# A change to a kernel

A Trainium2 kernel in raw Bass. Each change is traced through the code before it is run; then its result is given, and at the end why.

## The inputs

From the reference program:

~~~python
D_MODEL = 1024
BATCH = 1
SEQ = 128
DEPTH = 2
DEC_BATCH = 1
DEC_SEQ = 512
PAST_LEN = 128
GRID_W = 64
N_HEADS = 16
N_KV_HEADS = 4
HEAD_DIM = D_MODEL // N_HEADS
Q_W = N_HEADS * HEAD_DIM
KV_W = N_KV_HEADS * HEAD_DIM
AXIS_DIM = HEAD_DIM // 2
ROPE_THETA = 10000.0
Q_BLOCK = 128
D_CONV = D_MODEL // 2
CONV_K = 31
N_EXPERTS = 16
N_GROUPS = 4
EXPERTS_PER_GROUP = N_EXPERTS // N_GROUPS
TOP_K = 2
D_EXPERT = D_MODEL // 4
IN_W = Q_W + 2 * KV_W + 2 * D_CONV + 2 * D_MODEL
EPS = 1e-6
kernel_name = "hybrid_prefix_diffusion_gqa_conformer_moe_step"
_drawn_inputs = setup_inputs
def setup_inputs(seed: int = 0) -> dict:
    key = jax.random.key(seed)
    ks = jax.random.split(key, 32)
    f32 = jnp.float32
    def nrm(k, shape, scale):
        return jax.random.normal(k, shape, f32) * scale
    D = D_MODEL
    return {
        'x_prompt': nrm(ks[0], (BATCH, SEQ, D), 1.0),
        'x_sample': nrm(ks[1], (DEC_BATCH, DEC_SEQ, D), 1.0),
        'cache_k': nrm(ks[2], (DEC_BATCH, DEPTH, PAST_LEN, N_KV_HEADS, HEAD_DIM), 1.0),
        'cache_v': nrm(ks[3], (DEC_BATCH, DEPTH, PAST_LEN, N_KV_HEADS, HEAD_DIM), 1.0),
        'c': nrm(ks[4], (DEC_BATCH, D), 1.0),
        'c_ctx': nrm(ks[5], (D,), 1.0),
        'norm1_g': 1.0 + nrm(ks[6], (DEPTH, D), 0.02),
        'w_ada': nrm(ks[7], (DEPTH, D, 6 * D), 0.5 * D ** -0.5),
        'b_ada': nrm(ks[8], (DEPTH, 6 * D), 0.02),
        'w_in': nrm(ks[9], (DEPTH, D, IN_W), D ** -0.5),
        'q_norm_g': 1.0 + nrm(ks[10], (DEPTH, HEAD_DIM), 0.02),
        'k_norm_g': 1.0 + nrm(ks[11], (DEPTH, HEAD_DIM), 0.02),
        'w_attn_o': nrm(ks[12], (DEPTH, Q_W, D), Q_W ** -0.5),
        'conv_w': nrm(ks[13], (DEPTH, CONV_K, D_CONV), CONV_K ** -0.5),
        'conv_b': nrm(ks[14], (DEPTH, D_CONV), 0.02),
        'conv_ln_g': 1.0 + nrm(ks[15], (DEPTH, D_CONV), 0.02),
        'conv_ln_b': nrm(ks[16], (DEPTH, D_CONV), 0.02),
        'w_conv_o': nrm(ks[17], (DEPTH, D_CONV, D), D_CONV ** -0.5),
        'w_out': nrm(ks[18], (DEPTH, D, D), D ** -0.5),
        'norm2_g': 1.0 + nrm(ks[19], (DEPTH, D), 0.02),
        'w_router': nrm(ks[20], (D, N_EXPERTS), D ** -0.5),
        'router_bias': nrm(ks[21], (N_EXPERTS,), 0.01),
        'w_gate': nrm(ks[22], (DEPTH, N_EXPERTS, D, D_EXPERT), D ** -0.5),
        'w_up': nrm(ks[23], (DEPTH, N_EXPERTS, D, D_EXPERT), D ** -0.5),
        'w_down': nrm(ks[24], (DEPTH, N_EXPERTS, D_EXPERT, D), D_EXPERT ** -0.5),
        'final_norm_g': 1.0 + nrm(ks[25], (D,), 0.02),
    }
def setup_inputs(seed=0):
    import zlib
    import numpy as np
    out = dict(_drawn_inputs(seed))
    spreads = {}
    factors = {'cache_k': 3.371,
     'cache_v': 2.797,
     'q_norm_g': 3.439,
     'conv_ln_g': 3.364,
     'conv_ln_b': 6.157,
     'final_norm_g': 2.795}
    for name, (base, spread) in spreads.items():
        noise = np.random.default_rng([zlib.crc32(name.encode()), seed]).standard_normal(out[name].shape)
        drawn = base * np.exp(spread * noise) if base else spread * noise
        out[name] = __import__('jax').numpy.asarray(drawn.astype(out[name].dtype))
    for name, factor in factors.items():
        out[name] = (out[name] * factor).astype(out[name].dtype)
    return out
~~~

## The kernel

This version passes the check below. Parts that the changes do not touch are left out, as marked.

~~~python
import itertools
from contextlib import ExitStack
import numpy as np
import concourse.bass as bass
from concourse import mybir
F32, F32R = mybir.dt.float32, mybir.dt.float32r
U32, I32 = mybir.dt.uint32, mybir.dt.int32
ALU, ACT, AX = mybir.AluOpType, mybir.ActivationFunctionType, mybir.AxisListType
P = 128
D = 1024
DEPTH = 2
KC = D // P
LT, NT = 4, 5
NLAT, NTOK = LT * P, NT * P
# ... lines 15 to 18 left out
DC, CCH = 512, 4
TAPS, PAD = 31, 15
NE, NG, EPG, DE = 16, 4, 4, 256
EPS = 1e-6
UNIT = 2048
CW = PAD + NLAT + PAD + PAD + P + PAD
CO = CW - 2 * PAD
# ... lines 26 to 33 left out
N_QKV, N_GLU, N_ADA, N_GATE, N_CO, N_OUT = 6, 4, 24, 16, 4, 4
U_QKV = 0
U_GLU = U_QKV + N_QKV
U_ADA = U_GLU + N_GLU
U_GATE = U_ADA + N_ADA
U_CO = U_GATE + N_GATE
U_OUT = U_CO + N_CO
U_MOE = U_OUT + N_OUT
# ... lines 42 to 47 left out
MODW = 4 * 512
NJ = MODW // 512
MOD_ORDER = (1, 2, 0)
ADA_HEADS = N_ADA // 2
class Ledger:
# ... lines 53 to 55 left out
        self.count = {"before": {}, "layer": {}, "after": {}}
# ... lines 57 to 61 left out
        self.count[self.section][sem] = n
# ... lines 63 to 69 left out
                sem, section, _ = self.events["drained", name]
                n[section, b] = n.get((section, b), 0) + 1
                self.events["drained", name] = (sem, section, n[section, b])
    def value(self, event, l, previous):
        event = self.known.alias.get(event, event)
        sem, section, n = self.known.events[event]
        before = self.known.count["before"].get(sem, 0)
        per = self.known.count["layer"].get(sem, 0)
# ... lines 78 to 88 left out
        self.led, self.sems, self.l, self.steps = ledger, sems, None, 0
    def at(self, *event, previous=False):
        if self.led.known is None:
            return self.sems("uncounted"), 1
        sem, value = self.led.value(event, self.l, previous)
        return self.sems(sem), value
    def up(self, sem, *event, by=1):
        self.led.raised(sem, event or None, by)
        return self.sems(sem), by
# ... lines 98 to 100 left out
    def bank(self, name):
        return self.led.banks.get(name, 0) if self.led.known is None else self.led.known.banks[name]
    def filled(self, name):
        return self.up(f"psum_full{self.bank(name)}", "filled", name)
    def drained(self, name):
        return self.up(f"psum_drained{self.bank(name)}", "drained", name)
# ... lines 107 to 110 left out
def _build(nc, io, out, ledger, ctx):
    semd = {}
    def sems(name):
        if name not in semd:
            semd[name] = ctx.enter_context(nc.semaphore(name))
        return semd[name]
    base = (nc.sbuf_base + 63) // 64 * 64
    KB = 1024
    R_RAW = base
    R_W = R_RAW + 16 * KB
    R_Q = R_W + 32 * KB
    R_U = R_Q + 20 * KB
    R_A = R_U + 40 * KB
    R_G = R_A + 73 * KB
    R_C = R_G + 11 * KB
    top = [R_C]
    def at(name, shape, dt, offset):
        return nc.alloc_sbuf_tensor_at(name, shape, dt, offset=offset)
    def const(name, shape, dt=F32):
        n = int(np.prod(shape[1:])) * 4
        t = at(name, shape, dt, top[0])
        top[0] += (n + 31) // 32 * 32
        assert top[0] <= nc.sbuf_usable_end, name
        return t
    raw = at("raw", [P, 2, UNIT], F32, R_RAW)
    raw_x = [at(f"raw_x{i}", [P, UNIT], F32, R_A + (68 + 8 * i) * KB) for i in range(2)]
    w_hi = at("w_hi", [P, 2, UNIT], F32R, R_W)
    w_lo = at("w_lo", [P, 2, UNIT], F32R, R_W + 16 * KB)
# ... lines 139 to 147 left out
    k_hi = at("k_hi", [P, NKV, 6 * P], F32R, R_A)
    k_lo = at("k_lo", [P, NKV, 6 * P], F32R, R_A + 12 * KB)
    v_hl = at("v_hl", [P, 6, NKV, 2 * DH], F32R, R_A + 24 * KB)
    q_sts = [at("q_st0", [P, 2, NLAT], F32R, R_A + 36 * KB), at("q_st1", [P, 2, NLAT], F32R, R_W + 12 * KB)]
    q_cx = at("q_cx", [P, NH, P], F32R, R_W)
    cpt_hi = at("cpt_hi", [P, GQ * P], F32R, R_W + 8 * KB)
    cpt_lo = at("cpt_lo", [P, GQ * P], F32R, R_W + 10 * KB)
    ctxp = at("ctxp", [P, GQ, P], F32, R_W + 16 * KB)
    cosb = at("cosb", [DH, GQ * P], F32, R_W + 18 * KB)
    probs = at("probs", [P, 2, LT, NTOK], F32, R_A + 41 * KB)
    pt_hi = at("pt_hi", [P, 3, NLAT], F32R, R_A + 61 * KB)
    pt_lo = at("pt_lo", [P, 3, NLAT], F32R, R_A + 67 * KB)
    kr = at("kr", [P, 6, KVW], F32, R_A + 41 * KB)
    vr = at("vr", [P, 6, KVW], F32, R_A + 47 * KB)
    sq = at("sq", [P, D], F32, R_A + 61 * KB)
    rot = at("rot", [P, D], F32, R_A + 65 * KB)
    glu = at("glu", [P, CCH, CW], F32, R_G)
    sgb = at("sgb", [P, 2, NTOK], F32, R_A + 53 * KB)
# ... lines 166 to 172 stand in the diff
    cn = at("cn", [P, NT, DC], F32, R_G)
    c_hi = at("c_hi", [P, CCH, NTOK], F32R, R_U)
    c_lo = at("c_lo", [P, CCH, NTOK], F32R, R_U + 10 * KB)
    c_f = at("c_f", [P, 2, NTOK], F32, R_U + 30 * KB)
    m_hi = at("m_hi", [P, KC, NTOK], F32R, R_A)
    m_lo = at("m_lo", [P, KC, NTOK], F32R, R_A + 20 * KB)
# ... lines 179 to 182 left out
    a2_row = at("a2_row", [P, 2, D], F32, R_A + 40 * KB)
    b2_row = at("b2_row", [P, 2, D], F32, R_A + 48 * KB)
    n2_row = at("n2_row", [P, D], F32, R_A + 56 * KB)
    u2 = at("u2", [P, NT, D], F32, R_U)
    ha_t = at("ha_t", [P, 2, KC, P], F32, R_U + 28 * KB)
    e0_gu = at("e0_gu", [P, 2, KC, DE], F32, R_A + 8 * KB)
    e0_dn = at("e0_dn", [P, 2, D], F32, R_A + 40 * KB)
# ... lines 190 to 209 left out
    late = [R_W + 16 * KB]
# ... lines 211 to 216 left out
    ident = const("ident", [P, P])
    ones = const("ones", [P, P])
    tri = const("tri", [P, P])
    cs = const("cs", [P, KC, 32])
    craw = const("craw", [P, 2, KC])
    cosr = const("cosr", [P, LT, DH])
    sinr = const("sinr", [P, LT, DH])
    rq = at("rq", [P, 2, LT, DH], F32, R_A + 69 * KB)
    rk = at("rk", [P, 2, LT, DH], F32, R_A + 71 * KB)
    gq = const("gq", [P, 2, DH])
# ... lines 227 to 233 stand in the diff
    lnb = const("lnb", [P, CCH])
    ssq = const("ssq", [P, 8])
    std = const("std", [P, 8])
    rstd = const("rstd", [P, 8])
    hss = const("hss", [P, NT, NH + NKV])
    hrs = const("hrs", [P, NT, NH + NKV])
    nmax = const("nmax", [P, 2, LT])
    rsum = const("rsum", [P, 2, 2, LT])
    cmax = const("cmax", [P, GQ])
    csum = const("csum", [P, GQ])
    bst = const("bst", [P, NT, 6])
    bag = const("bag", [P, NT, 2])
    adab = at("adab", [P, 2, 512], F32, R_W + 24 * KB)
    mrow = at("mrow", [P, 2, 512], F32, R_W + 28 * KB)
    osb_at = top[0]
    osb = const("osb", [DH, NLAT])
# ... lines 250 to 278 left out
    tbase = const("tbase", [P, 1])
# ... lines 280 to 292 left out
    tab_u = routed("tab_u", [P, 2, MAXT + 1], U32)
    tab_w = routed("tab_w", [P, MAXT])
    csum5 = routed("csum5", [P, NE])
# ... lines 296 to 301 stand in the diff
    mod_d = dram("mod_d", (2, 6 * D))
    h_d = dram("h_d", (NTOK, D))
    ha_d = dram("ha_d", (NTOK, D))
# ... lines 305 to 312 left out
        def take(self, name, bank=None):
# ... lines 314 to 319 left out
    def ALIAS(event, of):
        ledger.alias[event] = of
# ... lines 322 to 329 left out
    def w_of(n, hi):
        if n in (U_QKV + 2, U_QKV + 3):
            return (wx_lo, wx_hi)[hi][:, n % 2, :]
        return (w_lo, w_hi)[hi][:, n % 2, :]
    def gate_units(b):
        return U_GATE + 2 * b, U_GATE + 2 * b + 1
    block = ctx.enter_context(nc.Block())
    @block.tensor
    def _(eng):
        T = Counts(ledger, sems)
        last = {}
        def fill(name, bank=None):
            b = fills.take(name, bank)
            if b in last:
                eng.wait_ge(*T.at("drained", last[b]))
            last[b] = name
            return b
# ... lines 347 to 357 left out
        eng.wait_ge(*T.at("ident"))
        eng.wait_ge(*T.at("cs"))
        for k in range(KC):
            ada("first", k, raw_slot(k % 4), T.at("w_first", k))
            if k == 3:
                eng.wait_ge(*T.at("n1_in"))
                b = fill(("n1T",))
                mm(ps[0:DEPTH * KC, b, 0:P], n1col[:, :, :].rearrange("p l k -> p (l k)"), ident[:, :], start=True, stop=True).then_inc(*T.filled(("n1T",)))
# ... lines 366 to 368 left out
        with eng.Fori(0, DEPTH) as l:
# ... lines 370 to 391 left out
            def first_columns(t):
                b = fill(("qkv", 0, t), 4 + t % 4)
                eng.wait_ge(*T.at("u_lo", t))
                for kh in range(2):
                    if t == 0:
                        eng.wait_ge(*T.at("w_lo", U_QKV + kh))
# ... lines 398 to 522 left out
            for j in range(CCH):
                eng.wait_ge(*T.at("w_lo", U_GLU + j))
# ... lines 525 to 578 left out
                values(h + 1, 0)
            def conv_tokens():
                eng.wait_ge(*T.at("cv"))
                for t in range(NT):
# ... lines 583 to 609 stand in the diff
                    b = fill(("bw",))
                    eng.wait_ge(*T.at("c2_in", 1))
                    for k in range(KC):
                        ins = mm(ps[0:2, b, 0:NE], c2col[:, :, 0, k], wr[:, k, :], start=(k == 0), stop=(k == KC - 1))
                    ins.then_inc(*T.filled(("bw",)))
                if b8 == 6:
                    b = fill(("blog",))
                    eng.wait_ge(*T.at("drained", ("bw",)))
                    mm(ps[:, b, 0:2 * NE], ones[0:2, :], bwm[:, :, :].rearrange("p i e -> p (i e)"), start=True, stop=True).then_inc(*T.filled(("blog",)))
                if b8 % 2 == 0:
                    eng.wait_ge(*T.at("w_lo", U_CO + b8 // 2))
                    s = (U_CO + b8 // 2) % 2
                feature_rows([("co", b8, i) for i in range(2)], s, lambda k, b8=b8: k * 256 + b8 % 2 * P, CCH, (c_hi, c_lo))
            def ha_transposes(t, half):
                b = fill(("haT", t, half), 5 + half)
# ... lines 625 to 642 left out
            for nh in range(2):
                for kh in range(2):
                    n = U_OUT + 2 * nh + kh
                    eng.wait_ge(*T.at("w_lo", n))
# ... lines 647 to 785 left out
    def size(n):
        if U_GATE <= n < U_CO and (n - U_GATE) % 2 == 1:
            return KC * P
        if U_CO <= n < U_OUT:
            return CCH * 256
        return UNIT
    A_hs = h_d.rearrange("(t p) d -> p t d", p=P)
    @block.sync
    def _(eng):
        S = Counts(ledger, sems)
# ... lines 796 to 801 left out
        with eng.Fori(0, DEPTH) as l:
# ... lines 803 to 830 left out
            for u in range(N_ADA):
                g, k = divmod(u, KC)
                of = l if MOD_ORDER[g] else DEPTH - 1 - l
                c0 = MOD_ORDER[g] * MODW
# ... lines 835 to 849 left out
            def part(k):
# ... lines 851 to 873 left out
            with eng.Fori(0, n_over) as j:
                o = o0 + j + 1
                of = eng.value_load(start_i[0:1, bass.ds(j, 1)], min_val=0, max_val=NE - 1)
                def over(k):
                    src = io[part(k)][l, bass.ds(of, 1), :, :].rearrange("a (p c) n -> p (a c) n", p=P)
# ... lines 879 to 898 left out
    def _(eng):
        A = Counts(ledger, sems)
# ... lines 901 to 907 left out
        with eng.Fori(0, DEPTH) as l:
# ... lines 909 to 997 left out
            def exps_of(h, t):
# ... lines 999 to 1004 left out
                ins = act(probs[:, h % 2, t, :].rearrange("p (a b) -> p a b", a=2), ps[:, b0:b0 + 2, 0:HALF], ACT.Exp,
                          bias=nmax[:, h % 2, t:t + 1], accum_out=rsum[:, h // 2 % 2, h % 2, t:t + 1])
# ... lines 1007 to 1019 left out
            def probs_hi(h, kc):
# ... lines 1021 to 1028 left out
                act(pt_hi[:, k % 3, :], ps[:, b, :], ACT.Copy).then_inc(*A.up("a_pt", "pt_hi", h, kc))
            def ctx_hi(g):
# ... lines 1031 to 1036 left out
                act(cpt_hi[:, :], ps[:, b, :], ACT.Copy).then_inc(*A.up("a_pt", "cpt_hi", g))
            def out_half(h):
# ... lines 1039 to 1044 left out
                act(osb[:, :], ps[DH:P, b, :], ACT.Copy).then_inc(*A.up("a_o", "o_half", h))
            def ctx_out_half(g):
# ... lines 1047 to 1052 left out
                act(cosb[:, :], ps[DH:P, b, :], ACT.Copy).then_inc(*A.up("a_o", "oc_half", g))
            for j in range(CCH):
                if j + 2 < N_GLU:
                    hi(U_GLU + j + 2)
                if j >= 2:
                    eng.wait_ge(*A.at("glu", j - 2))
# ... lines 1059 to 1070 left out
            for h in range(-2, NH + 4, 2):
# ... lines 1072 to 1085 left out
                if h == NH - 2:
                    hi(U_GATE)
                    hi(U_GATE + 1)
# ... lines 1089 to 1099 left out
                probs_hi(h + 2, 1)
                exps(h + 3, 0)
                out_half(h + 1)
            eng.wait_ge(*A.at("drained", ("RB", NH // 2 - 1)))
# ... lines 1104 to 1111 stand in the diff
                    eng.wait_ge(*A.at("drained", ("ao", b8 - 1, 1)))
                for i in range(2):
                    eng.wait_ge(*A.at("filled", ("gta", b8, i)))
                    b = A.bank(("gta", b8, i))
                    act(sga[:, i * HALF:(i + 1) * HALF], ps[:, b, 0:HALF], ACT.Sigmoid).then_inc(*A.drained(("gta", b8, i)))
                if b8 == 0:
                    eng.wait_ge(*A.at("o_split"))
                for i in range(2):
                    eng.wait_ge(*A.at("filled", ("gtc", b8, i)))
# ... lines 1121 to 1136 stand in the diff
                    eng.wait_ge(*A.at("merged", b8))
                    act(m_hi[:, b8, :], m_t[:, b8, :], ACT.Copy).then_inc(*A.up("a_m", "m_hi", b8))
            eng.wait_ge(*A.at("filled", ("co", KC - 1, 1)))
# ... lines 1140 to 1142 left out
            for i in range(2):
                eng.dma_start(g1_row[:, i, :], mod_d[i:i + 1, G1:G1 + D].broadcast_to([P, D])).then_inc(*A.up("rows_in", by=16))
            eng.dma_start(h_in[:, :, :], A_hs).then_inc(*A.up("rows_in", "h_in", by=16))
            for i in range(2):
                eng.dma_start(a2_row[:, i, :], mod_d[i:i + 1, SC2:SC2 + D].broadcast_to([P, D])).then_inc(*A.up("rows_in", by=16))
                eng.dma_start(b2_row[:, i, :], mod_d[i:i + 1, SH2:SH2 + D].broadcast_to([P, D])).then_inc(*A.up("rows_in", by=16))
            eng.dma_start(n2_row[:, :], io["norm2_g"][bass.ds(l, 1), :].broadcast_to([P, D])).then_inc(*A.up("rows_in", "n2_in", by=16))
            for n in range(U_OUT + 2, U_MOE):
                hi(n)
            def ha_tr(t, half):
# ... lines 1153 to 1156 left out
                act(ha_t[:, t % 2, 4 * half:4 * half + 4, :].rearrange("p c n -> p (c n)"), ps[:, b, :], ACT.Copy).then_inc(*A.drained(("haT", t, half)))
            def spread(t):
# ... lines 1159 to 1163 left out
                act(std[:, t:t + 1], ssq[:, t:t + 1], ACT.Sqrt, bias=eps[:, :], scale=1.0 / D).then_inc(*A.up("a_ss", "std2", t))
# ... lines 1165 to 1177 left out
            act(xe[:, :, :], ident[:, 0:1].unsqueeze(2).broadcast_to([P, 2, D]), ACT.Copy, scale=0.0).then_inc(*A.up("a_xe", "xe_zero"))
# ... lines 1179 to 1181 left out
            def xt_hi_of(e):
                eng.wait_ge(*A.at("xt_full", e))
                act((xt_hi if 0 < e < NE else xt_f)[:, :, :].rearrange("p (a c) n -> p a (c n)", a=2), ps[:, 0:2, :], ACT.Copy).then_inc(*A.up("xt_hi", "xt_hi", e))
            xt_hi_of(0)
            for e in range(NE):
                eng.wait_ge(*A.at("gu_full", e))
                act(sg[:, :], ps[:, 2, 0:DE], ACT.Silu).then_inc(*A.up("sg_ready", "sg_ready", e))
# ... lines 1189 to 1192 left out
                act((ht_hi if e else ht_f)[:, :, :].rearrange("p c n -> p (c n)"), ps[:, 3, 0:2 * P], ACT.Copy).then_inc(*A.up("ht_hi", "ht_hi", e))
# ... lines 1194 to 1199 left out
            eng.wait_ge(*A.at("w_lo", UNIT_OF[NE - 1, 0]))
            for i in range(2):
                eng.dma_start(g2_row[:, i, :], mod_d[i:i + 1, G2:G2 + D].broadcast_to([P, D])).then_inc(*A.up("g2_in", "g2_in", i, by=16))
# ... lines 1203 to 1210 left out
            with eng.Fori(0, n_over) as j:
                o = o0 + j + 1
                eng.wait_ge(sems("ov_gu"), o + 1)
                act(sg[:, :], ps[:, 2, 0:DE], ACT.Silu).then_inc(sems("ov_sg"), 1)
                eng.wait_ge(sems("ov_ht"), o)
                act(ht_f[:, :, :].rearrange("p c n -> p (c n)"), ps[:, 3, 0:2 * P], ACT.Copy).then_inc(sems("ov_hts"), 1)
                eng.wait_ge(sems("ov_xt"), o + 1)
                act(xt_f[:, :, :].rearrange("p (a c) n -> p a (c n)", a=2), ps[:, 0:2, :], ACT.Copy).then_inc(sems("ov_xts"), 1)
# ... lines 1219 to 1226 left out
    def _(eng):
        V = Counts(ledger, sems)
# ... lines 1229 to 1231 left out
        eng.sem_inc(*V.up("v_lo"))
# ... lines 1233 to 1241 left out
        def scale_row(g):
# ... lines 1243 to 1245 left out
            v.scalar_tensor_tensor(out=rows, in0=rows, scalar=1.0, in1=n1row[64:P, :], op0=ALU.add, op1=ALU.mult).then_inc(*V.up("v_arow", "arow", g))
# ... lines 1247 to 1252 left out
        with eng.Fori(0, DEPTH) as l:
            V.l = l
            def lo(n):
                eng.wait_ge(*V.at("w_hi", n))
                if n < U_MOE:
                    if n == U_QKV:
                        eng.wait_ge(*V.at("arow", "first"))
# ... lines 1260 to 1266 stand in the diff
            def um_of(t):
                eng.wait_ge(*V.at("std1", t))
                v.reciprocal(rstd[:, t:t + 1], std[:, t:t + 1]).then_inc(*V.step())
# ... lines 1270 to 1280 left out
            def u_lo_of(t):
# ... lines 1282 to 1284 left out
                v.tensor_tensor(u_lo[:, :, t * P:(t + 1) * P], ps[:, b:b + 2, :].rearrange("p a (c n) -> p (a c) n", n=P),
                                u_hi[:, :, t * P:(t + 1) * P].bitcast(F32), ALU.subtract).then_inc(*V.drained(("uT", t, 0)))
                ALIAS(("drained", ("uT", t, 1)), ("drained", ("uT", t, 0)))
                ALIAS(("u_lo", t), ("drained", ("uT", t, 0)))
# ... lines 1289 to 1310 left out
            for x, rr in ((0, rq), (1, rk)):
                v.tensor_tensor(rr[:, 0, :, :], cosr[:, :, :], gq[:, x:x + 1, :].broadcast_to([P, LT, DH]), ALU.mult).then_inc(*V.step())
                v.tensor_tensor(rr[:, 1, :, :], sinr[:, :, :], gp[:, x:x + 1, :].broadcast_to([P, LT, DH]), ALU.mult).then_inc(*V.step())
                k_rope = V.steps
            def normed(x3, t, h0, nh, rr, gain, name):
                n = nh * DH
                v.tensor_tensor(x3, x3, hrs[:, t, h0:h0 + nh].unsqueeze(2).broadcast_to([P, nh, DH]), ALU.mult).then_inc(*V.step())
                eng.wait_ge(*V.at("v", V.steps))
                if t == LT:
                    v.tensor_tensor(x3, x3, gq[:, gain:gain + 1, :].broadcast_to([P, nh, DH]), ALU.mult).then_inc(*V.up("v_rope", name, t))
# ... lines 1321 to 1324 left out
                for a in range(2):
                    for y in range(2):
                        v.tensor_tensor(r4[:, :, a, y, :], x4[:, :, a, 1 - y, :],
                                        s4[:, a, y, :].unsqueeze(1).broadcast_to([P, nh, 16]), ALU.mult).then_inc(*V.step())
                eng.wait_ge(*V.at("v", V.steps))
                v.tensor_tensor(x3, x3, rr[:, 0, t:t + 1, :].broadcast_to([P, nh, DH]), ALU.mult).then_inc(*V.step())
# ... lines 1331 to 1450 left out
            def probs_lo(h, kc):
# ... lines 1452 to 1457 left out
                v.tensor_tensor(pt_lo[:, k, :], ps[:, b, :], pt_hi[:, k, :].bitcast(F32), ALU.subtract).then_inc(*V.drained(("PT", h, kc)))
            def ctx_lo(g):
# ... lines 1460 to 1464 left out
                v.tensor_tensor(cpt_lo[:, :], ps[:, b, :], cpt_hi[:, :].bitcast(F32), ALU.subtract).then_inc(*V.drained(("PTc", g)))
# ... lines 1466 to 1484 left out
            def glu_of(j):
                for i in range(2):
# ... lines 1487 to 1489 left out
                    if i == 0:
                        v.tensor_tensor(glu[:, j, PAD:PAD + HALF], ps[:, b, 0:HALF], sgb[:, j % 2, 0:HALF], ALU.mult).then_inc(*V.drained(("ga", j, i)))
                    else:
                        n = NLAT - HALF
                        v.tensor_tensor(glu[:, j, PAD + HALF:PAD + NLAT], ps[:, b, 0:n], sgb[:, j % 2, HALF:NLAT], ALU.mult).then_inc(*V.step())
                        v.tensor_tensor(glu[:, j, PAD + CTX0:PAD + CTX0 + P], ps[:, b, n:HALF], sgb[:, j % 2, NLAT:NTOK], ALU.mult).then_inc(*V.drained(("ga", j, i)))
                ALIAS(("glu", j), ("drained", ("ga", j, 1)))
# ... lines 1497 to 1545 left out
            for k in range(KC):
                eng.wait_ge(*V.at("o_hi", k))
                v.tensor_tensor(o_lo[:, k, :].rearrange("p (t n) -> p t n", t=NT), o_t[:, :, k, :],
                                      o_hi[:, k, :].rearrange("p (t n) -> p t n", t=NT).bitcast(F32), ALU.subtract).then_inc(*V.up("v_oh", *(("o_split",) if k == KC - 1 else ())))
# ... lines 1550 to 1558 stand in the diff
                    b = V.bank(("cvT", t))
                    v.bn_stats(bst[:, t, :], ps[:, b, :]).then_inc(*V.step())
                    k = V.steps
                eng.wait_ge(*V.at("v", k))
# ... lines 1563 to 1568 left out
                for t in range(NT):
                    eng.wait_ge(*V.at("filled", ("cvT", t)))
                    b = V.bank(("cvT", t))
                    v.tensor_scalar(cn[:, t, :], ps[:, b, :], bag[:, t, 0:1], rstd[:, t:t + 1], ALU.subtract, ALU.mult).then_inc(*V.drained(("cvT", t)))
                for t in range(NT):
# ... lines 1574 to 1597 stand in the diff
            for i in range(2):
                v.scalar_tensor_tensor(out=c2col[:, i, 1, :], in0=c2col[:, i, 1, :], scalar=1.0, in1=n2col[:, :], op0=ALU.add, op1=ALU.mult).then_inc(*V.step())
            eng.wait_ge(*V.at("v", V.steps))
# ... lines 1601 to 1609 stand in the diff
            for b8 in range(KC):
                for i in range(2):
                    h0 = i * HALF
# ... lines 1613 to 1622 left out
                if b8 == 3:
                    eng.wait_ge(*V.at("filled", ("bw",)))
                    b = V.bank(("bw",))
                    v.tensor_scalar(bwm[:, 0, :], ps[0:2, b, 0:NE], ident[0:2, 0:1], None, ALU.mult).then_inc(*V.step())
                    v.tensor_scalar(bwm[:, 1, :], ps[0:2, b, 0:NE], ident[0:2, 1:2], None, ALU.mult).then_inc(*V.drained(("bw",)))
# ... lines 1628 to 1676 left out
            v.tensor_tensor(lg[:, :, :], lg[:, :, :], bc(ssq[:, 0:NT]), ALU.subtract).then_inc(*V.step())
# ... lines 1678 to 1685 left out
            v.tensor_tensor(sel[:, :, :], lg[:, :, :], rb[:, :].unsqueeze(1).broadcast_to([P, NT, NE]), ALU.add).then_inc(*V.step())
# ... lines 1687 to 1761 left out
            src = 1
            for d in (1, 2, 4, 8):
# ... lines 1764 to 1767 left out
                src = dst
# ... lines 1769 to 1884 left out
        V.l = None
# ... lines 1886 to 1895 left out
        A = Counts(ledger, sems)
# ... lines 1897 to 1905 left out
    def _(eng):
        G = Counts(ledger, sems)
        g_ = nc.gpsimd
        ledger.section = "before"
        def dma(dst, src, sem, *event):
            eng.dma_start(dst, src).then_inc(*G.up(sem, *event, by=16))
# ... lines 1912 to 1918 left out
        g_.memset(cs[:, :, :], 0.0).then_inc(*G.up("g_c"))
        g_.memset(eps[:, :], EPS).then_inc(*G.up("g_c", "eps"))
        g_.memset(n1row[:, :], 0.0).then_inc(*G.up("g_c"))
        g_.memset(ident[:, :], 0.0).then_inc(*G.up("g_c", "id0"))
        g_.memset(ones[:, :], 1.0).then_inc(*G.up("g_c", "ones"))
        g_.memset(tri[:, :], 1.0).then_inc(*G.up("g_c", "tri0"))
        eng.wait_ge(*G.at("tri0"))
        eng.sem_inc(sems("passed_G"), 1)
        g_.affine_select(out=tri[:, :], in_=tri[:, :], compare_op=ALU.is_ge, fill=0.0, base=-1, pattern=[[1, P]], channel_multiplier=-1).then_inc(*G.up("g_c", "tri"))
        g_.affine_select(out=ident[:, :], in_=ident[:, :], compare_op=ALU.not_equal, fill=1.0, base=0, pattern=[[-1, P]], channel_multiplier=1).then_inc(*G.up("g_c", "ident_g"))
        g_.iota(iot128[:, :], pattern=[[1, P]], base=0, channel_multiplier=0, allow_small_or_imprecise_dtypes=True).then_inc(*G.up("g_c"))
        g_.iota(grpof[:, :], pattern=[[1, NG], [0, EPG]], base=0, channel_multiplier=0, allow_small_or_imprecise_dtypes=True).then_inc(*G.up("g_c"))
        g_.iota(tokid[:, :], pattern=[[P, NT]], base=0, channel_multiplier=1, allow_small_or_imprecise_dtypes=True).then_inc(*G.up("g_c"))
        g_.memset(adab[:, :, :], 0.0).then_inc(*G.up("g_c", "ident"))
        eng.wait_ge(*G.at("ident"))
        eng.sem_inc(sems("passed_G"), 1)
        def bias(g, of):
            src = io["b_ada"][of, (0 if g == "first" else g) * MODW:((0 if g == "first" else g) + 1) * MODW].rearrange("(j n) -> j n", j=NJ)
            for i in range(2):
                dma(adab[i:P:32, mod_slot(g), :], src, f"ada_b{g}", *(("ada_bias", g) if i else ()))
        def modulation(g):
            eng.wait_ge(*G.at(*(("drained", ("ada", g)) if g in (1, 2) else ("arow", g))))
            eng.sem_inc(sems("passed_G"), 1)
            for i in range(2):
                c0 = 0 if g == "first" else g * MODW
# ... lines 1944 to 1954 left out
        eng.sem_inc(sems("passed_G"), 1)
        dma(n1_d, n1t[:, :], "g_n1d", "n1_out")
        eng.wait_ge(*G.at("n1_out"))
        eng.sem_inc(sems("passed_G"), 1)
# ... lines 1959 to 1962 left out
        eng.sem_inc(sems("passed_G"), 1)
# ... lines 1964 to 1967 left out
        with eng.Fori(0, DEPTH) as l:
            G.l = l
            def lo(n):
                eng.wait_ge(*G.at("w_hi", n))
                if n == U_GATE + 1:
                    eng.wait_ge(*G.at("mod_out", 2))
                    eng.sem_inc(sems("passed_G"), 1)
                    eng.wait_ge(*G.at("mod_out", 0))
                    eng.sem_inc(sems("passed_G"), 1)
                if n >= U_MOE:
                    g_.tensor_tensor(expert_half(n, 0), expert_raw(n), expert_half(n, 1).bitcast(F32), ALU.subtract).then_inc(*G.up("g_lo", "w_lo", n))
                    return
                k = size(n)
                g_.tensor_tensor(w_lo[:, n % 2, 0:k], raw[:, n % 2, 0:k], w_hi[:, n % 2, 0:k].bitcast(F32), ALU.subtract).then_inc(*G.up("g_lo", "w_lo", n))
            for x, name in enumerate(("q_norm_g", "k_norm_g")):
                dma(gq[:, x, :], io[name][bass.ds(l, 1), :].broadcast_to([P, DH]), "g_small")
            dma(convw[:, :, :], io["conv_w_t"][l], "g_small")
            dma(convb[:, :], io["conv_b_cols"][l], "g_small")
            dma(lng[:, :], io["ln_g_cols"][l], "g_small")
            dma(n2col[:, :].rearrange("p (h c) -> p h c", h=2), io["norm2_g"][bass.ds(l, 1), :].rearrange("a (h p c) -> p (a h) c", h=2, p=P), "g_small")
            dma(lnb[:, :], io["ln_b_cols"][l], "g_small", "small_loaded")
            eng.wait_ge(*G.at("u_lo", NT - 1))
            eng.sem_inc(sems("passed_G"), 1)
            dma(kr[:, 0, :], io["cache_k"][0, l].rearrange("s h d -> s (h d)"), "cache")
            dma(vr[:, 0, :], io["cache_v"][0, l].rearrange("s h d -> s (h d)"), "cache", "cache_loaded")
            for n in range(U_QKV + 4, U_ADA):
                lo(n)
            eng.wait_ge(*G.at("h_stored", NT - 1, previous=True))
            eng.sem_inc(sems("passed_G"), 1)
            eng.wait_ge(*G.at("k_done", LT))
            eng.sem_inc(sems("passed_G"), 1)
            dma(out["new_k"][0, l].rearrange("s h d -> s (h d)"), kr[:, 5, :], "out_kv")
            dma(out["new_v"][0, l].rearrange("s h d -> s (h d)"), vr[:, 5, :], "out_kv", "kv_out")
# ... lines 2001 to 2009 stand in the diff
            norm_rows(DEPTH - 1 - l, "n1_loaded")
            bias(1, l)
            bias(2, l)
            def inverse_row(h2):
# ... lines 2014 to 2028 stand in the diff
            lo(U_GATE)
            inverse_row(7)
            lo(U_GATE + 1)
            eng.wait_ge(*G.at("drained", ("O", NH - 1)))
            eng.sem_inc(sems("passed_G"), 1)
            eng.wait_ge(*G.at("mod_out", 1))
            eng.sem_inc(sems("passed_G"), 1)
# ... lines 2036 to 2042 stand in the diff
            eng.wait_ge(*G.at("xe_zero"))
            eng.sem_inc(sems("passed_G"), 1)
            eng.wait_ge(*G.at("u2_out"))
            eng.sem_inc(sems("passed_G"), 1)
            def wait_apart(sem, value):
                eng.wait_ge(sems(sem), value)
                eng.sem_inc(sems("passed_G"), 1)
# ... lines 2050 to 2057 left out
            def gather_of(e):
                if e >= 2:
                    eng.wait_ge(*G.at("xt_full", e - 2))
                    eng.sem_inc(sems("passed_G"), 1)
                gather(e % 2, tab_u[:, 0, e:e + 1]).then_inc(*G.up(f"xe_landed{e % 2}", "xe_landed", e, by=16))
            def scatter_of(e):
                eng.wait_ge(*G.at("y_drained", e))
                eng.sem_inc(sems("passed_G"), 1)
# ... lines 2066 to 2076 left out
            eng.sem_inc(sems("passed_G"), 1)
# ... lines 2078 to 2080 left out
            eng.sem_inc(sems("passed_G"), 1)
            eng.wait_ge(*G.at("starts"))
            eng.sem_inc(sems("passed_G"), 1)
            n_over = eng.value_load(start_i[0:1, OVT:OVT + 1], min_val=1, max_val=OVT)
            o0 = eng.value_load(start_i[0:1, OVT + 1:OVT + 2], min_val=0, max_val=(DEPTH - 1) * OVT)
            with eng.Fori(0, n_over) as j:
# ... lines 2087 to 2089 left out
                g_.tensor_copy(gidx[:, :], tab_u[:, 0, bass.ds(j + NE + 1, 1)]).then_inc(sems("ov_idx"), 1)
                g_.tensor_copy(sidx[:, :], tab_u[:, 1, bass.ds(j + NE, 1)]).then_inc(sems("ov_idx"), 1)
# ... lines 2092 to 2095 left out
            for t in range(NT):
                eng.wait_ge(*G.at("h", t))
                eng.sem_inc(sems("passed_G"), 1)
                dma(h_d[t * P:(t + 1) * P, :], h_cur[:, t, :], "h_st", "h_stored", t)
        ledger.section = "after"
        G.l = None
        dma(fin_row[:, :], io["final_norm_g"].rearrange("(a e) -> a e", a=1).broadcast_to([P, D]), "fin_ld", "fin_in")
        for t in range(NT):
            eng.wait_ge(*G.at("y", t))
            eng.sem_inc(sems("passed_G"), 1)
# ... lines 2106 to 2110 left out
        eng.sem_inc(sems("passed_G"), 1)
        eng.wait_ge(*G.at("y_out", NT - 1))
        eng.sem_inc(sems("passed_G"), 1)
        eng.wait_ge(*G.at("kv_out"))
        eng.sem_inc(sems("passed_G"), 1)
# ... lines 2116 to 2126 left out
def kernel(**inputs):
# ... lines 2128 to 2144 left out
    def program(ledger):
        nc = bacc.Bacc("TRN2", target_bir_lowering=False, num_devices=1)
        io = {k: nc.dram_tensor(f"in_{k}", x.shape, mybir.dt.from_np(x.dtype), kind="ExternalInput").ap() for k, x in arrays.items()}
# ... lines 2148 to 2156 left out
~~~

## The check

Each version is built for the chip and then run in the instruction-level simulator with its race detector on. The run must end, and the outputs must be finite and agree with the reference within bounds. A version can fail by a data race, a semaphore race, a deadlock, NaN or inf, wrong values, a read of memory that it has not written, or a refusal by the build. The simulator fills memory that was never written with NaN and refuses most reads of bytes that still belong to an earlier tile. The race detector takes semaphore waits and drains, with what follows from them, as order. Queue order serves between TensorE's matmuls and transposes, except in the row-tile case below; on another engine it does not order a compute instruction's write after an earlier compute instruction's read, whatever the distance. It also counts as data races, when nothing orders them, two engines on one PSUM bank and 32-partition quadrant, reads included; two matmuls from different row tiles of one tiling mode into one bank and quadrant; and two Pool instructions in which different Q7 cores both read or both write the same 16 partitions, the cores being counted from each operand's start partition. A wait on an engine's compute instruction covers its earlier compute instructions. Most reads of SBUF or PSUM bytes last written under another tensor's name are refused, padding included.

## Change 1, to the kernel above

~~~diff
--- before.py
+++ after.py
@@ -166,7 +166,6 @@
     o_hi = at("o_hi", [P, KC, NTOK], F32R, R_A)
     o_lo = at("o_lo", [P, KC, NTOK], F32R, R_A + 20 * KB)
     sgc = at("sgc", [P, KC, NTOK], F32, R_A + 40 * KB)
-    cv = at("cv", [P, CCH, CO], F32, R_A + 60 * KB)
     sga = at("sga", [P, NTOK], F32, R_A + 60 * KB + 10752)
     o_t = at("o_t", [P, NT, KC, P], F32, R_Q)
     m_t = at("m_t", [P, KC, NTOK], F32, R_Q)
@@ -227,7 +226,7 @@
     gp = const("gp", [P, 2, DH])
     n1col = const("n1col", [P, DEPTH, KC])
     n1t = at("n1t", [DEPTH * KC, P], F32, R_A)
-    n1row = at("n1row", [P, 512], F32, R_W + 20 * KB)
+    n1row = at("n1row", [P, 512], F32, R_W + 18 * KB)
     convw = const("convw", [P, CCH, TAPS])
     convb = const("convb", [P, CCH])
     lng = const("lng", [P, CCH])
@@ -296,6 +295,11 @@
     gidx = routed("gidx", [P, 1], U32)
     sidx = routed("sidx", [P, 1], U32)
     wrow = routed("wrow", [P, 1], F32)
+    cv0 = const("cv0", [P, CO])
+    cvs = [cv0[:, :]] + [glu[:, c, 0:CO] for c in range(CCH - 1)]
+    POOL_TAPS = 40
+    tap_list = [(c, k) for c in range(CCH) for k in range(TAPS)]
+    tap_tmp = at("tap_tmp", [P, CO], F32, R_W + 20 * KB)
     ps = ctx.enter_context(nc.psum_tensor("ps", [P, 8, 512], F32))
     def dram(name, shape, dt=F32):
         return nc.dram_tensor(name, shape, dt, kind="Internal").ap()
@@ -583,27 +587,30 @@
                     b = fill(("cvT", t))
                     c0 = t * P if t < LT else CTX0
                     for c in range(CCH):
-                        ins = nc.tensor.transpose(ps[:, b, c * P:(c + 1) * P], cv[:, c, c0:c0 + P], ident[:, :])
+                        ins = nc.tensor.transpose(ps[:, b, c * P:(c + 1) * P], cvs[c][:, c0:c0 + P], ident[:, :])
                     ins.then_inc(*T.filled(("cvT", t)))
+            def conv_columns():
+                eng.wait_ge(*T.at("cn"))
+                for c in range(CCH):
+                    for part, tiles in ((0, range(LT)), (1, (LT,))):
+                        b = fill(("cT", c, part))
+                        for i, t in enumerate(tiles):
+                            ins = nc.tensor.transpose(ps[:, b, i * P:(i + 1) * P], cn[:, t, c * P:(c + 1) * P], ident[:, :])
+                        ins.then_inc(*T.filled(("cT", c, part)))
             for b8 in range(KC):
-                if b8 == KC - 1:
+                if b8 == 6:
                     conv_tokens()
                 eng.wait_ge(*T.at("w_lo", gate_units(b8)[0]))
                 s = (gate_units(b8)[0]) % 2
                 feature_rows([("gta", b8, i) for i in range(2)], s, lambda k: k * 256, KC, (u_hi, u_lo))
                 feature_rows([("gtc", b8, i) for i in range(2)], s, lambda k: k * 256 + 128, KC, (u_hi, u_lo))
+                if b8 == KC - 1:
+                    conv_columns()
                 if b8 == 0:
                     eng.wait_ge(*T.at("o_split"))
                 eng.wait_ge(*T.at("w_lo", gate_units(b8)[1]))
                 s = (gate_units(b8)[1]) % 2
                 feature_rows([("ao", b8, i) for i in range(2)], s, lambda k: k * P, KC, (o_hi, o_lo))
-            eng.wait_ge(*T.at("cn"))
-            for c in range(CCH):
-                for part, tiles in ((0, range(LT)), (1, (LT,))):
-                    b = fill(("cT", c, part))
-                    for i, t in enumerate(tiles):
-                        ins = nc.tensor.transpose(ps[:, b, i * P:(i + 1) * P], cn[:, t, c * P:(c + 1) * P], ident[:, :])
-                    ins.then_inc(*T.filled(("cT", c, part)))
             eng.wait_ge(*T.at("c_lo", CCH - 1))
             for b8 in range(KC):
                 if b8 == 3:
@@ -1104,8 +1111,18 @@
             eng.wait_ge(*A.at("drained", ("Oc", NKV - 1)))
             for k in range(KC):
                 act(o_hi[:, k, :].rearrange("p (t n) -> p t n", t=NT), o_t[:, :, k, :], ACT.Copy).then_inc(*A.up("a_oh", "o_hi", k))
+            def silu_columns():
+                for c in range(CCH):
+                    if c >= 2:
+                        eng.wait_ge(*A.at("c_lo", c - 2))
+                    for part, (c0, n) in enumerate(((0, NLAT), (NLAT, P))):
+                        eng.wait_ge(*A.at("filled", ("cT", c, part)))
+                        b = A.bank(("cT", c, part))
+                        act(c_f[:, c % 2, c0:c0 + n], ps[:, b, 0:n], ACT.Silu, bias=lnb[:, c:c + 1], scale=lng[:, c:c + 1]).then_inc(*A.drained(("cT", c, part)))
+                    eng.wait_ge(*A.at("drained", ("cT", c, 1)))
+                    act(c_hi[:, c, :], c_f[:, c % 2, :], ACT.Copy).then_inc(*A.up("a_c", "c_hi", c))
             for b8 in range(KC):
-                if b8 == KC - 1:
+                if b8 == 6:
                     eng.wait_ge(*A.at("cv_var"))
                     act(std[:, 0:NT], bag[:, :, 1], ACT.Sqrt, bias=eps[:, :]).then_inc(*A.up("a_ss", "cstd"))
                 if b8 >= 1:
@@ -1121,16 +1138,9 @@
                     b = A.bank(("gtc", b8, i))
                     act(sgc[:, b8, i * HALF:(i + 1) * HALF], ps[:, b, 0:HALF], ACT.Sigmoid).then_inc(*A.drained(("gtc", b8, i)))
                 hi(gate_units(b8)[0] + 2)
+                if b8 == KC - 1:
+                    silu_columns()
                 hi(gate_units(b8)[1] + 2)
-            for c in range(CCH):
-                if c >= 2:
-                    eng.wait_ge(*A.at("c_lo", c - 2))
-                for part, (c0, n) in enumerate(((0, NLAT), (NLAT, P))):
-                    eng.wait_ge(*A.at("filled", ("cT", c, part)))
-                    b = A.bank(("cT", c, part))
-                    act(c_f[:, c % 2, c0:c0 + n], ps[:, b, 0:n], ACT.Silu, bias=lnb[:, c:c + 1], scale=lng[:, c:c + 1]).then_inc(*A.drained(("cT", c, part)))
-                eng.wait_ge(*A.at("drained", ("cT", c, 1)))
-                act(c_hi[:, c, :], c_f[:, c % 2, :], ACT.Copy).then_inc(*A.up("a_c", "c_hi", c))
             for j in range(N_CO):
                 hi(U_CO + j + 2)
                 for b8 in (2 * j, 2 * j + 1):
@@ -1260,7 +1270,8 @@
                         eng.wait_ge(*V.at("h", NT - 1, previous=True))
                     if n == U_QKV + 1:
                         eng.wait_ge(*V.at("mod_out", "first"))
-                    v.tensor_tensor(w_of(n, 0), raw[:, n % 2, :], w_of(n, 1).bitcast(F32), ALU.subtract).then_inc(*V.up("v_lo", "w_lo", n))
+                    k = size(n)
+                    v.tensor_tensor(w_of(n, 0)[:, 0:k], raw[:, n % 2, 0:k], w_of(n, 1)[:, 0:k].bitcast(F32), ALU.subtract).then_inc(*V.up("v_lo", "w_lo", n))
                     return
                 ins = v.tensor_tensor(expert_half(n, 0), expert_raw(n), expert_half(n, 1).bitcast(F32), ALU.subtract)
                 ins.then_inc(*V.up("v_lo", "w_lo", n))
@@ -1550,9 +1561,9 @@
             eng.wait_ge(*V.at("o_split"))
             eng.wait_ge(*V.at("drained", ("ga", CCH - 1, 1)))
             eng.wait_ge(*V.at("v", k_pad))
-            taps = [(k, c) for k in range(TAPS) for c in range(CCH)]
-            tap_step = {}
-            share = -(-len(taps) // (KC - 2))
+            eng.wait_ge(*V.at("tap", *tap_list[POOL_TAPS - 1]))
+            taps = tap_list[POOL_TAPS:]
+            bounds = [round(len(taps) * x / 5.5) for x in (0, 0.5, 1.5, 2.5, 3.5, 4.5, 5.5)]
             def conv_norm():
                 for t in range(NT):
                     eng.wait_ge(*V.at("filled", ("cvT", t)))
@@ -1574,24 +1585,32 @@
                     eng.wait_ge(*V.at("drained", ("cvT", t)))
                 ins = v.memset(ssq[:, 7:8], 0.0)
                 ins.then_inc(*V.up("v_cn", "cn"))
+            def c_lows():
+                for c in range(CCH):
+                    eng.wait_ge(*V.at("c_hi", c))
+                    v.tensor_tensor(c_lo[:, c, :], c_f[:, c % 2, :], c_hi[:, c, :].bitcast(F32), ALU.subtract).then_inc(*V.up("v_c", "c_lo", c))
             for b8 in range(KC):
-                for k, c in taps[b8 * share:(b8 + 1) * share]:
-                    src = glu[:, c, k:k + CO]
+                for c, k in taps[bounds[b8]:bounds[b8 + 1]] if b8 < 6 else ():
                     if k == 0:
-                        ins = v.tensor_scalar(cv[:, c, :], src, convw[:, c, 0:1], convb[:, c:c + 1], ALU.mult, ALU.add)
+                        eng.wait_ge(*V.at("v", V.steps))
+                        ins = v.tensor_scalar(cvs[c], glu[:, c, 0:CO], convw[:, c, 0:1], convb[:, c:c + 1], ALU.mult, ALU.add)
                     else:
-                        eng.wait_ge(*V.at("v", tap_step[(k - 1, c)]))
-                        ins = v.scalar_tensor_tensor(out=cv[:, c, :], in0=src, scalar=convw[:, c, k:k + 1], in1=cv[:, c, :],
+                        eng.wait_ge(*V.at("v", V.steps))
+                        ins = v.scalar_tensor_tensor(out=cvs[c], in0=glu[:, c, k:k + CO], scalar=convw[:, c, k:k + 1], in1=cvs[c],
                                                      op0=ALU.mult, op1=ALU.add)
                     ins.then_inc(*V.step())
-                    tap_step[(k, c)] = V.steps
+                if b8 == 5:
+                    ALIAS(("cv",), ("v", V.steps))
+                if b8 < KC - 1:
+                    lo(gate_units(b8 + 1)[0])
+                else:
+                    c_lows()
                 for i in range(2):
                     eng.wait_ge(*V.at("filled", ("ao", b8, i)))
                     b = V.bank(("ao", b8, i))
                     eng.wait_ge(*V.at("drained", ("gta", b8, i)))
                     v.tensor_tensor(m_t[:, b8, i * HALF:(i + 1) * HALF], ps[:, b, 0:HALF], sga[:, i * HALF:(i + 1) * HALF], ALU.mult).then_inc(*V.drained(("ao", b8, i)))
-                if b8 == KC - 2:
-                    ALIAS(("cv",), ("v", tap_step[(TAPS - 1, CCH - 1)]))
+                if b8 == 5:
                     conv_norm()
             eng.wait_ge(*V.at("c2_in", 1))
             eng.wait_ge(*V.at("small_loaded"))
@@ -1601,9 +1620,6 @@
             for i in range(2):
                 v.tensor_tensor(wr_a[:, i, :, :], wr[:, :, :], c2col[:, i, 1, :].unsqueeze(2).broadcast_to([P, KC, NE]), ALU.mult).then_inc(*V.step())
             ALIAS(("wr_a",), ("v", V.steps))
-            for c in range(CCH):
-                eng.wait_ge(*V.at("c_hi", c))
-                v.tensor_tensor(c_lo[:, c, :], c_f[:, c % 2, :], c_hi[:, c, :].bitcast(F32), ALU.subtract).then_inc(*V.up("v_c", "c_lo", c))
             def m_lo_of(b8):
                 eng.wait_ge(*V.at("m_hi", b8))
                 v.tensor_tensor(m_lo[:, b8, :], m_t[:, b8, :], m_hi[:, b8, :].bitcast(F32), ALU.subtract).then_inc(*V.up("v_m", "m_lo", b8))
@@ -2001,9 +2017,26 @@
             eng.wait_ge(*G.at("kv_out"))
             eng.sem_inc(sems("passed_G"), 1)
             g_.memset(ssq[:, 6:7], 0.0).then_inc(*G.up("g_c", "kv_free"))
+            taps = iter(tap_list[:POOL_TAPS])
+            def conv_taps(count):
+                for c, k in itertools.islice(taps, count):
+                    if k == 0:
+                        eng.wait_ge(*G.at("glu", c))
+                        if c:
+                            eng.wait_ge(*G.at("tap", c - 1, TAPS - 1))
+                        eng.sem_inc(sems("passed_G"), 1)
+                        ins = g_.tensor_scalar(cvs[c], glu[:, c, 0:CO], convw[:, c, 0:1], convb[:, c:c + 1], ALU.mult, ALU.add)
+                    else:
+                        eng.wait_ge(*G.at("tap", c, k - 1))
+                        g_.tensor_tensor(tap_tmp[:, :], glu[:, c, k:k + CO], convw[:, c, k:k + 1].broadcast_to([P, CO]), ALU.mult).then_inc(*G.up("g_tap", "product", c, k))
+                        eng.wait_ge(*G.at("product", c, k))
+                        ins = g_.tensor_tensor(cvs[c], cvs[c], tap_tmp[:, :], ALU.add)
+                    ins.then_inc(*G.up("g_tap", "tap", c, k))
             eng.wait_ge(*G.at(*used(U_ADA - 1)))
             eng.sem_inc(sems("passed_G"), 1)
-            g_.memset(n1row[:, :], 0.0).then_inc(*G.up("g_c"))
+            g_.memset(n1row[64:P, :], 0.0).then_inc(*G.up("g_c", "n1_zero"))
+            eng.wait_ge(*G.at("n1_zero"))
+            eng.sem_inc(sems("passed_G"), 1)
             g_.memset(adab[:, :, :], 0.0).then_inc(*G.up("g_c", "adab_zero"))
             eng.wait_ge(*G.at("adab_zero"))
             eng.sem_inc(sems("passed_G"), 1)
@@ -2014,15 +2047,20 @@
                 eng.wait_ge(*G.at("rinv", h2))
                 eng.sem_inc(sems("passed_G"), 1)
                 g_.tensor_copy(rrow[:, :, :, :], rinv[:, :, :].unsqueeze(3).broadcast_to([P, LT, 2, DH])).then_inc(*G.up("g_rr", "rrow", h2))
+            conv_taps(10)
             inverse_row(0)
+            conv_taps(6)
             inverse_row(1)
             modulation(1)
             bias(0, DEPTH - 1 - l)
-            inverse_row(2)
-            inverse_row(3)
+            for h2 in range(2, 4):
+                conv_taps(6)
+                inverse_row(h2)
             modulation(2)
             for h2 in range(4, 7):
+                conv_taps(6)
                 inverse_row(h2)
+            conv_taps(POOL_TAPS)
             modulation(0)
             eng.wait_ge(*G.at("drained", ("Oc", NKV - 1)))
             eng.sem_inc(sems("passed_G"), 1)
@@ -2036,7 +2074,9 @@
             for i in range(2):
                 dma(c2col[:, i, :, :].rearrange("p s (h c) -> p (s h) c", h=2),
                     mod_d[i, SH2:SH2 + 2 * D].rearrange("(r p c) -> p r c", p=P, c=4), "c2_ld", "c2_in", i)
-            for n in range(U_GATE + 2, U_MOE):
+            for b8 in range(1, KC):
+                lo(gate_units(b8)[1])
+            for n in range(U_CO, U_MOE):
                 lo(n)
             eng.wait_ge(*G.at("tab"))
             eng.sem_inc(sems("passed_G"), 1)
~~~

### Trace

1. The diff, in order.
   - `cv` at `R_A + 60 * KB` goes. `n1row` moves from `R_W + 20 * KB` to `R_W + 18 * KB`.
   - New: `cv0` (const), `cvs` over `glu`, `tap_tmp` at `R_W + 20 * KB`, and 40 Pool taps.
   - PE: transposes read `cvs`; `conv_tokens` moves to b8 == 6; `conv_columns` moves between gtc(7) and ao(7).
   - ACT: the variance root moves to b8 == 6, and `silu_columns` into b8 == 7.
   - V: `lo` takes `size(n)`; the remaining taps, the even gate units and `c_lows` go into the b8 loop.
   - G: narrower `n1row` memset, `conv_taps` between inverse rows, and from `U_GATE + 2` on only odd gate units in `lo`.

2. Addresses. CW = 15+512+15+15+128+15 = 700 and CO = 670, so `tap_tmp` takes 2680 bytes: R_W+20480 to R_W+23160. `n1row` takes 18–20 KB. `cosb` starts at the same 18 KB but has DH = 64 partitions. Does the moved `n1row` destroy `cosb`? In the loop the memset is `n1row[64:P, :]` and `scale_row` reads `n1row[64:P, :]`; `cosb` has 0–63. The rows that `norm_rows` writes are left out. The whole-tile memset is in "before", ahead of any `cosb`. `ctxp` ends at 18 KB. On the printed lines these are disjoint.

3. The partial memset starts at partition 64, so its Q7 cores count differently from a full-tile one. The following `adab` memset stands behind `wait n1_zero`. The earlier Pool write of those bytes, `lo(U_GLU + 2)`, is separated by the wait on `used(U_ADA - 1)`. Closed.

4. `cv0` adds 2688 bytes. The regions take 192 KB, and the printed constants up to `osb` come to roughly 9.7 KB. About 16 KB remain if 208 KB is usable, but several constants are left out, so the total cannot be formed.

5. Pool taps. `tap_list` runs c outside, k inside; the first 40 are (0,0)–(0,30) and (1,0)–(1,8). The calls take 10, 6, 6, 6, 6, 6, then 0 and 0, ending before `inverse_row(5)`. At (0,1) Pool waits tap(0,0), writes `tap_tmp`, waits product(0,1), then adds into `cv0`. At (0,2) the wait on tap(0,1) frees `tap_tmp`, whose last reader was that add. At (1,0) `cvs[1]` is `glu[:, 0, 0:CO]`, which channel 0 has just read: `G.at("tap", 0, 30)` is waited, and that tap itself waited its product. Read-then-write is covered by a semaphore each time.

6. Who wrote what Pool reads? `glu` data: wait ("glu", c), a DVE increment. `convw`: the only event on `g_small` is "small_loaded". V multiplies by `gq`, from the same group, for the rope before `k_done`, which G waits on; the exact wait line is left out. Pads: `k_pad` is a V step whose place is left out. If it precedes the `glu` products, the wait on `glu` covers it. This is the least visible point.

7. `tap_tmp` against its neighbours. First write: after `used(U_ADA - 1)`, which covers unit 8 in w_lo slot 0. Next overwrite: `lo(U_GATE)`, slot 0, 16–24 KB, on Pool; a write after a read that queue order does not cover. The last tap precedes `rrow` 5. A consumer of `rrow` 5 thereby also covers the tap. ACT reaches `hi(U_GATE)` at h == 14, after output halves that need earlier heads drained, and `lo` waits `w_hi`. The chain runs through partly hidden lines, but its shape orders the pair. `modulation(0)`, which waits `arow` from V, also stands in between.

8. V taps. `V.at("tap", 1, 8)` is waited before them, and a wait on a Pool compute instruction covers its earlier compute instructions. 84 taps remain; bounds are 0, 8, 23, 38, 53, 69, 84. The first is (1,9), in place on `glu[:,0]`; a middle one, (2,0), writes `glu[:,1]` after waiting all of V's steps; the last, (3,30), writes `glu[:,2]`. Every tap waits `V.steps`, so reads of `glu[:,1]` end before (2,0). For b8 of 6 and 7 the sequence is `()`, so no bound is indexed past the end.

9. `cv` aliases to the step of (3,30). PE waits it at b8 == 6, then transposes `cvs`. Does `cn` at R_G overwrite `glu` while PE still reads it? `conv_norm` follows the bn_stats loop, which waits filled cvT for all five tiles before the first `cn` write. Closed; PE then reads `cn` under its own name after the "cn" event.

10. Weights. V does `lo` for units 36, 38, ..., 48 (b8 0–6); G does 34, 35, then 37, ..., 49 and 50 to 57. Each unit has exactly one producer, and its event lives on `v_lo` or `g_lo`. Even gate units have size 2048, and `w_of` gives slot 0. V waits `w_hi` of n, which ACT makes after PE is done with n−2.

11. Is there a cycle at b8 5 to 6? V needs w_hi 46 before ao(5). ACT makes it after gtc(5), which needs neither V's ao(5) nor cvT. ACT's `hi(47)` needs PE's ao(5) matmuls, which precede `conv_tokens`. V then drains ao(5) and runs `conv_norm`; PE fills five cvT banks; ACT waits `cv_var` and supplies `cstd`; V drains the banks. Progress throughout.

12. b8 == 7: PE finishes gtc(7), then fills cT; ACT finishes its sigmoids and `hi(50)`, then drains cT; V runs `c_lows` before ao(7). ACT at c == 2 waits c_lo 0, which needs only c_hi 0. `hi(51)` needs ao(7), and it comes after silu. No cycle.

13. `c_f` and `c_hi` lie in R_U. The last u reads are gtc(7), before the cT fills in PE order. The Trainium skill's PSUM page says matmuls complete in program order, so filled cT covers those reads. `sga` and the freed `cv` bytes do not meet. Closed.

14. Every printed hazard has a line. The riskiest new access is the Pool overwrite of `glu[:, 0]`, closed by `G.at("tap", c - 1, TAPS - 1)`. Residual doubt: the pads' place on V, unseen tensors near R_W+22 KB, and the constant total. The forecast is a pass.

Verdict before the run: it passes the check (chance of passing: 75 in 100).

### Result

The version passed the check. It also gave the right result on a Trainium2 chip.

## Why change 1 passed

A near version failed with a data race:

~~~text
RaceCondition: Serialization hazard (Pool instruction with Q7 core 0 writing SBUF partitions 64-79 then Pool instruction with Q7 core 4 writing SBUF partitions 64-79): the earlier instruction is Pool instruction #58 and engine Pool is only synchronized with Pool instructions through #57 when the current instruction issues; two Q7 cores both reading, or both writing, the same 16 SBUF partitions at the same time can corrupt data and hang the Pool engine (seen on trn2 hardware). Make the Pool engine wait for the earlier instruction's completion before it issues the current one.
Earlier instruction:
[cut]
~~~

From that version to this one:

~~~diff
--- before.py
+++ after.py
@@ -2035,5 +2035,7 @@
             eng.wait_ge(*G.at(*used(U_ADA - 1)))
             eng.sem_inc(sems("passed_G"), 1)
-            g_.memset(n1row[64:P, :], 0.0).then_inc(*G.up("g_c"))
+            g_.memset(n1row[64:P, :], 0.0).then_inc(*G.up("g_c", "n1_zero"))
+            eng.wait_ge(*G.at("n1_zero"))
+            eng.sem_inc(sems("passed_G"), 1)
             g_.memset(adab[:, :, :], 0.0).then_inc(*G.up("g_c", "adab_zero"))
             eng.wait_ge(*G.at("adab_zero"))
~~~

The easiest place to break is the pair of neighbouring Pool memsets before the new taps. `g_.memset(n1row[64:P, :], 0.0)` starts at partition 64, so Q7 core 0 writes partitions 64-79. `g_.memset(adab[:, :, :], 0.0)` starts at partition 0, so core 4 writes the same partitions. The bytes differ; the rule concerns the partitions. It comes from the check and the message: two Pool instructions in which different cores write the same 16 partitions count as a data race when nothing orders them, and the message asks for a wait on the first one's completion.

`eng.wait_ge(*G.at("n1_zero"))`, on the event that the first memset raises, is that wait. In the near version the memset raised `g_c` without a named event and nothing waited on it before the `adab` memset. Its message names core 0, then core 4, on partitions 64-79, with Pool synchronised only through #57 when #58 is the earlier instruction; core 0 on partitions 64-79 fits an operand that starts at partition 64, and the lines that differ only add a wait on the `n1row` memset, so #58 is that memset. Before the change the memset covered all of `n1row[:, :]`, so both memsets used the same core for each partition.

The taps hold by their own waits: `G.at("product", c, k)` before each add, `G.at("tap", c, k - 1)` before `tap_tmp` is rewritten, and `V.at("tap", *tap_list[POOL_TAPS - 1])` before VectorE continues.

The trace in hindsight. The forecast was right. Step 3 decided it: it saw the changed core count and closed it with `n1_zero`. No conclusion of a step is false; step 9 only misplaces the `bn_stats` loop, which is the first loop of `conv_norm` itself, with the `cn` writes after it. Recounted: 700 and 670 columns, `tap_tmp` to R_W+23160, 40 = 10 + 5 × 6 Pool taps, 84 VectorE taps with the stated bounds, units 46, 47, 50 and 51.

Step 3 tested only the earlier Pool write of the same bytes; the nearer Pool neighbour, `g_.memset(ssq[:, 6:7], 0.0)`, covers all partitions from start 0 and was not tested. The message's "synchronized ... through #57" suggests that it was covered, likely.

Steps 2, 4, 6 and 7 leaned on left-out lines. The pass settles, for the checker, the space, the pads and the `tap_tmp` overlap.

To carry over. When a Pool instruction's start partition changes, compare the Q7 core of each 16-partition group with that of the earlier Pool instructions that nothing orders before it, even where the bytes differ, and where different cores both read or both write a group, find a wait or an explicit drain that covers the earlier one.
